# A change to a kernel

A Trainium2 kernel in raw Bass. Each change is traced through the code before it is run; then its result is given, and at the end why.

## The inputs

From the reference program:

~~~python
D_MODEL = 1024
BATCH = 1
SEQ = 512
DEPTH = 1
N_META = 16
ATT_HEADS = 8
ATT_HEAD_DIM = D_MODEL // 16
ATT_WIDTH = ATT_HEADS * ATT_HEAD_DIM
KV_LATENT = D_MODEL // 8
IDX_HEADS = 4
IDX_DIM = D_MODEL // 16
TOPK_MAX = 256
Q_BLOCK = 128
ML_HEADS = 4
ML_V_DIM = D_MODEL // 8
ML_QK_DIM = ML_V_DIM // 2
ML_WIDTH = ML_HEADS * ML_V_DIM
ML_CHUNK = 64
CONV_WIDTH = 4
GATE_SOFTCAP = 15.0
M_INIT = -1e30
D_FF = ((8 * D_MODEL // 3 + 255) // 256) * 256
LN_EPS = 1e-5
IN_SIZES = (ATT_WIDTH, KV_LATENT, IDX_HEADS * IDX_DIM, IDX_DIM, IDX_HEADS,
            2 * ML_HEADS * ML_QK_DIM, ML_WIDTH, ML_WIDTH, ML_HEADS, ML_HEADS)
D_IN = sum(IN_SIZES)
kernel_name = "hymba_dsa_mlstm_macaron_deepnorm"
_drawn_inputs = setup_inputs
def setup_inputs(seed: int = 0) -> dict:
    key = jax.random.key(seed)
    ks = jax.random.split(key, 24)
    beta = (8 * DEPTH) ** -0.25
    f32 = jnp.float32
    def nrm(k, shape, scale):
        return jax.random.normal(k, shape, f32) * scale
    return {
        "x": nrm(ks[0], (BATCH, SEQ, D_MODEL), 1.0),
        "meta_tokens": nrm(ks[1], (N_META, D_MODEL), 1.0),
        "ln1_g": 1.0 + nrm(ks[2], (DEPTH, D_MODEL), 0.02),
        "ln1_b": nrm(ks[3], (DEPTH, D_MODEL), 0.02),
        "ffn1_w_gate": nrm(ks[4], (DEPTH, D_MODEL, D_FF), D_MODEL ** -0.5),
        "ffn1_w_up": nrm(ks[5], (DEPTH, D_MODEL, D_FF), D_MODEL ** -0.5),
        "ffn1_w_down": nrm(ks[6], (DEPTH, D_FF, D_MODEL), D_FF ** -0.5 * beta),
        "w_in": nrm(ks[7], (DEPTH, D_MODEL, D_IN), D_MODEL ** -0.5),
        "w_uk": nrm(ks[8], (DEPTH, ATT_HEADS, ATT_HEAD_DIM, KV_LATENT), ATT_HEAD_DIM ** -0.5),
        "w_uv": nrm(ks[9], (DEPTH, ATT_HEADS, KV_LATENT, ATT_HEAD_DIM), KV_LATENT ** -0.5),
        "kv_norm_g": 1.0 + nrm(ks[10], (DEPTH, KV_LATENT), 0.02),
        "conv_w": nrm(ks[11], (DEPTH, CONV_WIDTH, 2 * ML_HEADS * ML_QK_DIM), CONV_WIDTH ** -0.5),
        "b_igate": nrm(ks[12], (DEPTH, ML_HEADS), 0.1),
        "b_fgate": jnp.linspace(3.0, 6.0, ML_HEADS, dtype=f32)[None, :] + nrm(ks[13], (DEPTH, ML_HEADS), 0.1),
        "ml_norm_g": 1.0 + nrm(ks[14], (DEPTH, ML_WIDTH), 0.02),
        "w_out": nrm(ks[15], (DEPTH, D_MODEL, D_MODEL), D_MODEL ** -0.5 * beta),
        "ln2_g": 1.0 + nrm(ks[16], (DEPTH, D_MODEL), 0.02),
        "ln2_b": nrm(ks[17], (DEPTH, D_MODEL), 0.02),
        "ffn2_w_gate": nrm(ks[18], (DEPTH, D_MODEL, D_FF), D_MODEL ** -0.5),
        "ffn2_w_up": nrm(ks[19], (DEPTH, D_MODEL, D_FF), D_MODEL ** -0.5),
        "ffn2_w_down": nrm(ks[20], (DEPTH, D_FF, D_MODEL), D_FF ** -0.5 * beta),
        "ln3_g": 1.0 + nrm(ks[21], (DEPTH, D_MODEL), 0.02),
        "ln3_b": nrm(ks[22], (DEPTH, D_MODEL), 0.02),
    }
def setup_inputs(seed=0):
    import zlib
    import numpy as np
    out = dict(_drawn_inputs(seed))
    spreads = {}
    factors = {'kv_norm_g': 8.0,
     'b_igate': 64.0,
     'ml_norm_g': 44.838,
     'ln2_g': 2.832,
     'ln2_b': 2.835,
     'ln3_g': 7.568,
     'ln3_b': 7.78}
    for name, (base, spread) in spreads.items():
        noise = np.random.default_rng([zlib.crc32(name.encode()), seed]).standard_normal(out[name].shape)
        drawn = base * np.exp(spread * noise) if base else spread * noise
        out[name] = __import__('jax').numpy.asarray(drawn.astype(out[name].dtype))
    for name, factor in factors.items():
        out[name] = (out[name] * factor).astype(out[name].dtype)
    return out
~~~

## The kernel

This version passes the check below. Parts that the changes do not touch are left out, as marked.

~~~python
from contextlib import ExitStack
import numpy as np
import concourse.bass as bass
from concourse import mybir
F32 = mybir.dt.float32
F32R = mybir.dt.float32r
ALU = mybir.AluOpType
ACT = mybir.ActivationFunctionType
AX = mybir.AxisListType
P = 128
D = 1024
KT = D // P
N_META = 16
SEQ = 512
T = N_META + SEQ
HT = T // 2
# ... lines 17 to 29 left out
START = [0] + [N_META + P * j for j in range(4)]
ROWS = [N_META] + [P] * 4
NT = len(START)
END = [s + r for s, r in zip(START, ROWS)]
# ... lines 34 to 38 left out
HALF_FT = FT // 2
HALF_SEQ = SEQ // 2
# ... lines 41 to 61 left out
WARM_START, WARM_NORM = 8, 20
# ... lines 63 to 71 left out
META_ROWS = 32
def build(nc, a, out):
    ctx = ExitStack()
    with ctx:
        def sb(name, shape, dt=F32, scope=ctx):
            return scope.enter_context(nc.sbuf_tensor(name, shape, dt))
        def sem(name):
            return ctx.enter_context(nc.semaphore(name))
        ps = ctx.enter_context(nc.psum_tensor("ps", [P, 8, 512], F32))
        def pair(b):
            return ps[:, b:b + 2, 0:HT]
        x = sb("x", [P, KT, T])
        wraw = sb("wraw", [P, 2, UW])
        whi = sb("whi", [P, 2, UW], F32R)
        wlo = sb("wlo", [P, 2, UW], F32R)
        sil = sb("sil", [P, 2, T])
        ht = sb("ht", [P, 2, T])
# ... lines 89 to 94 stand in the diff
        def flat(v, p):
            return v if p == 0 else v[:, N_META:T]
        def bank(b, p):
            return pair(b) if p == 0 else ps[:, b, :]
        def moving(v, p):
            if p == 0:
                return [(e, HT, v[:, e * HT:(e + 1) * HT]) for e in range(2)]
            return [(0, SEQ, v[:, N_META:T])]
        def halves(v):
            return v.rearrange("p (b n) -> p b n", b=2)
        def part(v, p, e):
            return v[:, e * HT:(e + 1) * HT] if p == 0 else v[:, N_META + e * HALF_SEQ:N_META + (e + 1) * HALF_SEQ]
        def part_bank(b, p, e):
            return ps[:, b + e, 0:(HT, HALF_SEQ)[p]]
        def parts(v, p):
            return halves(v) if p == 0 else halves(v[:, N_META:T])
        def part_banks(b, p):
            return ps[:, b:b + 2, 0:(HT, HALF_SEQ)[p]]
# ... lines 113 to 193 left out
        SC_OFF = [None] + [sum(END[1:j]) for j in range(1, NT)]
# ... lines 195 to 250 left out
        F = []
        for p in range(3):
            names = ["gate_done", "silu_done", "mul_done", "hh_done", "hl_done"] if p != 1 else []
            names += ["z_done"]
            if p != 2:
                names += ["sq_done", "sums_done", "zsum_done", "stats_done", "mu2_done", "var_done", "varc_done",
                          "sd_done", "rstd_done", "sub_done", "norm_done", "hi_done", "aff_done", "split_done", "part_done", "own_done"]
# ... lines 258 to 263 stand in the diff
        idx_done = sem("idx_done")
        relu_done = sem("relu_done")
        acc_done = sem("acc_done")
        idx_masked = sem("idx_masked")
        keep_ready = sem("keep_ready")
        bias_ready = sem("bias_ready")
# ... lines 270 to 344 left out
        out_pool = sem("out_pool")
        stored = sem("stored")
        def gain(q):
            return ps[:, (1, 7)[q % 2], :]
        def offset(q):
# ... lines 350 to 355 stand in the diff
        def filled(eng, use):
            if use % 2 == 0:
                eng.wait_ge(half_done, use // 2 + 1)
            else:
                eng.wait_ge(w_used, MIX0 + use // 2 + 1)
# ... lines 361 to 371 left out
        def _(sp):
# ... lines 373 to 375 left out
            def slot_free(u, first):
                if not first:
# ... lines 378 to 411 left out
            def ffn(p):
# ... lines 413 to 423 left out
                if p == 2:
                    sp.wait_ge(w_used, u0 + FT)
                    sp.dma_start(gb[:, 0, :], a["ln3_g"].broadcast_to([P, D])).then_inc(gb_in, 16)
                    sp.dma_start(gb[:, 1, :], a["ln3_b"].broadcast_to([P, D])).then_inc(gb_in, 16)
# ... lines 428 to 440 left out
            def load_mixer_params():
# ... lines 442 to 444 left out
                sp.dma_start(kvg[:, :], a["kv_norm_g"].broadcast_to([P, LAT])).then_inc(par_in, 16)
                sp.dma_start(bg[:, 0:4], a["b_igate"].broadcast_to([P, 4])).then_inc(par_in, 16)
                sp.dma_start(bg[:, 4:8], a["b_fgate"].broadcast_to([P, 4])).then_inc(par_in, 16)
# ... lines 448 to 459 left out
        def _(pool):
# ... lines 461 to 465 left out
            def constants():
# ... lines 467 to 469 left out
                pool.memset(mean_w[:, :], 1.0 / D).then_inc(const_ready, 1)
            def x_lo(k, hi_sem, n, done, p):
                pool.wait_ge(hi_sem, n)
                pool.tensor_tensor(flat(xl[:, k, :], p), flat(x[:, k, :], p), flat(xh[:, k, :], p).bitcast(F32), ALU.subtract)\
                    .then_inc(done, 1)
            def sums(p):
# ... lines 476 to 482 left out
                pool.memset(zsum, 0.0).then_inc(s["sums_done"], 1)
                pool.memset(ssum, 0.0).then_inc(s["sums_done"], 1)
                pool.wait_ge(s["sums_done"], 2)
                zs, ss = flat(zsum, p), flat(ssum, p)
                def add(m, sq_slot, n):
                    pool.wait_ge(s["z_done"], n)
                    pool.tensor_tensor(zs, zs, flat(x[:, m, :], p), ALU.add).then_inc(s["zsum_done"], 1)
                    pool.wait_ge(s["sq_done"], n)
                    pool.tensor_tensor(ss, ss, flat(sil[:, sq_slot, :], p), ALU.add).then_inc(s["sums_done"], 1)
                    pool.wait_ge(s["zsum_done"], n)
                    pool.wait_ge(s["sums_done"], n + 2)
# ... lines 494 to 509 left out
            def mixer():
# ... lines 511 to 548 left out
                def split_latents():
# ... lines 550 to 552 left out
                    pool.tensor_tensor(clo, cmat, chi.bitcast(F32), ALU.subtract).then_inc(c_lo, 1)
# ... lines 554 to 560 left out
                for i, row in enumerate((e_arg, lf_row)):
                    pool.wait_ge(parted_hi, i + 1)
                    pool.tensor_tensor(parted[32:36, i, N_META:T], row[:, N_META:T], parted[0:4, i, N_META:T].bitcast(F32),
                                       ALU.subtract).then_inc(parted_lo, 1)
# ... lines 565 to 598 left out
        def _(act):
# ... lines 600 to 604 left out
            def hi(u, s, width, late):
                act.wait_ge(raw_in[s], landed(u, s, late))
                act.wait_ge(w_used, u - 1)
                act.activation(whi[:, s, 0:width], wraw[:, s, 0:width], ACT.Copy).then_inc(w_hi, 1)
            def input_hi():
                def x_hi(k):
                    i = [k1 > k for _, k1 in X_LOADS].index(True)
                    act.wait_ge(x_in[i], 16)
                    act.activation(xh[:, k, :], x[:, k, :], ACT.Copy).then_inc(xin_hi, 1)
                def w_first(m):
                    act.wait_ge(first_in[m], 16)
                    act.activation(first_part(whi, m), first_part(wraw, m), ACT.Copy).then_inc(first_hi, 1)
# ... lines 617 to 623 left out
                act.activation(second_parts(whi), second_parts(wraw), ACT.Copy).then_inc(w_hi, 1)
# ... lines 625 to 627 left out
                act.activation(whi[:, 1, 0:HALF_W], wraw[:, 1, 0:HALF_W], ACT.Copy).then_inc(first_hi, 1)
                act.wait_ge(raw_in[1], 32)
                act.activation(whi[:, 1, HALF_W:UW], wraw[:, 1, HALF_W:UW], ACT.Copy).then_inc(w_hi, 1)
            def ffn(p):
                s, u0, late = F[p], UNIT0[p], p > 0
                def hidden(f):
                    act.wait_ge(s["gate_done"], GATE0[p] + f + 1)
                    act.activation(cols(sil[:, f, :], p), bank(4 * f, p), ACT.Silu).then_inc(s["silu_done"], 1)
                def combined_hi(r):
                    act.wait_ge(tsum_ready, 2 * p + r + 1)
                    act.activation(combined(r, p, 0), combined_raw(r, p), ACT.Copy).then_inc(tsum_hi, 1)
                def block_hi(i, g, b):
# ... lines 640 to 644 left out
                    done = (w_hi, 1) if b == 6 else (part_hi, 1)
                    act.activation(block_of(whi, b), block_source(g, b), ACT.Copy).then_inc(*done)
# ... lines 647 to 657 left out
                def gate_silu(i, t):
                    act.wait_ge(merged, count4(p, i, 0, 2 + 2 * t))
                    act.activation(flat(sil[:, t, :], p), flat(sil[:, t, :], p), ACT.Silu).then_inc(s["silu_done"], 1)
# ... lines 661 to 744 left out
            def last_rows(t):
                act.wait_ge(z_turned, KT + t)
                act.activation(zrow[:, 2 * t:2 * t + 2, D - P:D], ps[:, 5 + t, 0:HALF_SEQ].rearrange("p (j c) -> p j c", j=2),
                               ACT.Copy).then_inc(z_copied, 1)
                act.wait_ge(var3_done, t + 1)
                act.activation(sd3[:, 2 * t:2 * t + 2], mv3[:, 2 * t:2 * t + 2, 1], ACT.Sqrt).then_inc(sd3_done, 1)
            def copy_rows(m, e):
                act.wait_ge(z_turned, m + 1)
                act.activation(zrow[:, :, bass.ts(m, P)], ps[:, 4 + e, :].rearrange("p (j c) -> p j c", j=4), ACT.Copy)\
                    .then_inc(z_copied, 1)
            def square(p, m, e):
                s = F[p]
                act.wait_ge(s["z_done"], m + 1)
                act.wait_ge(s["sums_done"], m + 1)
                act.activation(flat(sil[:, e, :], p), flat(x[:, m, :], p), ACT.Square).then_inc(s["sq_done"], 1)
            def norm(p):
                s = F[p]
                for e in range(2):
                    act.wait_ge(s["z_done"], KT + e)
# ... lines 764 to 772 stand in the diff
                for k in range(KT):
                    act.wait_ge(s["norm_done"], k + 1)
                    if k == 0:
                        act.wait_ge(vec_in, 16)
                    g, b = vec[:, V_G[p] + k:V_G[p] + k + 1], vec[:, V_B[p] + k:V_B[p] + k + 1]
# ... lines 778 to 787 left out
            def proj_out(n, src, dst, func=ACT.Copy):
                filled(act, n)
                act.activation(dst, src, func).then_inc(proj_evac, 1)
            def mixer():
                for c in range(2):
                    proj_out(c, ps[:, 2 * c, :], qi[:, c, N_META:T])
                hi(MIX0 + 2, 0, UW, False)
                for n, (j0, j1) in ((2, (0, 4)), (3, (4, 5))):
                    filled(act, n)
                    src = ps[:, 4:6, :] if n == 2 else ps[:, 6, 0:256]
                    dst = cs[:, j0:j1, :].rearrange("p j n -> p (j n)")
                    act.activation(halves(dst) if n == 2 else dst, src, ACT.Copy)
                    tiles = src.rearrange("p b (j n) -> p (b j) n", n=256) if n == 2 else src.unsqueeze(1)
                    act.activation(ki2[:, j0:j1, :].rearrange("p j (e c) -> p j e c", e=2),
                                   tiles[:, :, S_KI:S_KI + 64].unsqueeze(2).broadcast_to([P, j1 - j0, 2, 64]), ACT.Copy)\
# ... lines 803 to 805 left out
                act.activation(crms[:, 1, :], crms[:, 0, :], ACT.Sqrt).then_inc(c_sd, 1)
                act.wait_ge(ki_turned, 1)
                act.activation(kit[:, 0:END[3]], ps[:, 4, 0:END[3]], ACT.Copy)
                act.activation(kit[:, END[3]:T], ps[:, 5, 0:P], ACT.Copy).then_inc(ki_ready, 1)
                proj_out(4, ps[:, 0, :], qa[:, 0, N_META:T])
                for k in range(4 * (NT - 1)):
# ... lines 812 to 816 left out
                    dst = like_keys(sil[0:ROWS[j], k % 2, 0:END[j]], END[j])
                    act.activation(dst, src, ACT.Relu).then_inc(relu_done, 1)
# ... lines 819 to 825 left out
                act.activation(ct[:, END[3]:T], ps[:, 5, 0:P], ACT.Copy).then_inc(ct_ready, 1)
                act.activation(chi[:, :, :], cmat, ACT.Copy).then_inc(c_hi, 1)
                hi(MIX0 + 4, 0, UW, False)
                act.wait_ge(pad_ready, 3)
                act.activation(picks[:, :], wt_flat[0:36, 0:6 * P], ACT.Copy).then_inc(picks_ready, 1)
# ... lines 831 to 835 left out
                for i, row in enumerate((e_arg, lf_row)):
                    act.wait_ge(arg_ready, 1)
                    act.wait_ge(picks_ready, 2)
                    act.activation(parted[0:4, i, N_META:T], row[:, N_META:T], ACT.Copy).then_inc(parted_hi, 1)
# ... lines 840 to 865 left out
                def copy_num(j):
                    for c, b in ((0, 4), (1, 7)):
                        act.wait_ge(num_done, 2 * (j - 1) + c + 1)
                        act.activation(nums[:, c::2, j - 1, :], ps[:, b, 0:2 * VW].rearrange("p (h v) -> p h v", h=2),
                                       ACT.Copy).then_inc(num_copied, 1)
# ... lines 871 to 873 left out
                act.activation(tok[:, :, 0:4], tt[:, :, 0, 0:4], ACT.Copy, scale=-1.0).then_inc(tok_ready, 1)
# ... lines 875 to 901 left out
                for h in range(QL_DVE, ATT_H):
                    act.wait_ge(ql_done, h + 1)
                    act.activation(ql[:, h, N_META:T], ps[:, 4 + h % 4, :], ACT.Copy).then_inc(ql_ready, 1)
# ... lines 905 to 909 left out
            def mlstm_sd():
                act.wait_ge(ml_var, 1)
                act.activation(mls[:, 0, :], mls[:, 0, :], ACT.Sqrt).then_inc(ml_sd, 1)
            def mlstm_hi(h):
                act.wait_ge(yml_ready, h + 1)
                act.activation(xh[:, 4 + h, N_META:T], yml(h), ACT.Copy).then_inc(yml_hi, 1)
            def attention():
# ... lines 917 to 928 left out
                def weights_hi(G, tiles):
                    for i in tiles:
                        t = TP0[G] + i
                        R = META_ROWS if i == 0 else P
# ... lines 933 to 935 left out
                        act.activation(pt_h[t % 2][0:R, :], ps[0:R, t % 2, :], ACT.Copy).then_inc(pt_hi, 1)
                late, turned_late = None, None
                for G in range(GROUPS + 1):
# ... lines 939 to 949 left out
                    if G >= 1:
# ... lines 951 to 954 left out
                        act.activation(olt[g], ps[:, 3, :], ACT.Copy).then_inc(ol_ready, 1)
# ... lines 956 to 962 left out
            def att_hi(j):
                act.wait_ge(yt_turned, j)
                act.activation(xh[:, 0:4, START[j]:END[j]], ps[:, 2, :].rearrange("p (c r) -> p c r", c=4),
                               ACT.Copy).then_inc(ya_hi, 1)
# ... lines 967 to 975 left out
            for q in SHARED_ROWS:
                act.wait_ge(centred, q + 1)
                v = half_row(zrow, q)
                act.activation(v, v, ACT.Copy, scale=rstd3[:, q // 2:q // 2 + 1]).then_inc(scaled, 1)
        @block.tensor
        def _(pe):
# ... lines 982 to 996 left out
            def ffn(p):
                s, u0 = F[p], UNIT0[p]
                def low_ready(k):
                    if p == 0:
                        pe.wait_ge(x_split, k + 1)
                    elif k >= KT - OWN_LO:
                        pe.wait_ge(F[1]["own_done"], k - (KT - OWN_LO) + 1)
                    else:
                        pe.wait_ge(F[1]["split_done"], k + 1)
# ... lines 1006 to 1009 left out
                def first_passes(k, ms, passes):
                    if 2 in passes:
                        low_ready(k)
                    else:
                        pe.wait_ge(xin_hi if p == 0 else F[1]["hi_done"], k + 1)
# ... lines 1015 to 1060 left out
                def quad(i, g, first=False):
# ... lines 1062 to 1067 left out
                    def tokens(r):
# ... lines 1069 to 1080 left out
                    product(2, 4 * g + 2, tokens(0), True).then_inc(part_used, 1)
                    weights(3)
                    pe.wait_ge(snapped, count4(p, i, g, 1))
                    product(3, 4 * g, tokens(1), False).then_inc(part_used, 1)
                    weights(4)
                    product(4, 4 * g + 3, tokens(2), True).then_inc(part_used, 1)
# ... lines 1087 to 1091 left out
                    product(6, 4 * g, tokens(3), False).then_inc(w_used, 1)
# ... lines 1093 to 1105 left out
                def down(m, b, u):
                    for half in range(2):
                        pe.wait_ge(w_lo, u + (half + 1))
                        for k in range(HALF_FT):
                            kk = half * HALF_FT + k
                            if isinstance(m, int) and m == 0:
                                pe.wait_ge(s["hl_done"], HID0[p] + kk + 1)
                            mm = down_product(half, k, kk, b)
# ... lines 1114 to 1116 left out
                def turn_z(m, b, n):
                    pe.wait_ge(s["z_done"], n)
                    if not (isinstance(m, int) and m == 0):
                        pe.wait_ge(z_copied, m)
                    for j in range(4):
                        mm = pe.transpose(ps[:, b, j * P:(j + 1) * P], ht[:, b - 4, START[j + 1]:END[j + 1]], ident[:, :])
# ... lines 1123 to 1125 left out
                with pe.Fori(1, KT // 2 - 1) as i:
                    for e in range(2):
                        pe.wait_ge(s["z_done"], 2 * i + (e - 1))
                        down(2 * i + e, 2 * e, 4 * i + (u0 + FT + 2 * e))
                pe.wait_ge(s["z_done"], KT - 3)
                down(KT - 2, 0, u0 + FT + 2 * (KT - 2))
                pe.wait_ge(s["z_done"], KT - 2)
# ... lines 1133 to 1136 left out
            def first_down_by_tokens(u):
                for e, half, k0, k1 in ((0, 0, 0, HALF_FT), (1, 0, 0, 4), (0, 1, 0, HALF_FT), (1, 0, 4, HALF_FT),
                                        (1, 1, 0, HALF_FT)):
                    pe.wait_ge(w_lo, u + (half + 1))
                    for k in range(k0, k1):
                        kk = half * HALF_FT + k
                        w_h, w_l = whi[:, half, k * P:(k + 1) * P], wlo[:, half, k * P:(k + 1) * P]
                        a_h, a_l = part(hh[:, place_of(kk), :], 0, e), part(hl[:, kk, :], 0, e)
                        dst = part_bank(2, 0, e)
                        pe.matmul(dst, w_h, a_h, start=(kk == 0), stop=False)
# ... lines 1147 to 1153 stand in the diff
                        mm.then_inc(w_used, 1)
            def last_out_by_tokens():
                s = (MIX0 + MIX_UNITS - 1) % 2
                for e in range(2):
                    tokens = slice(N_META + e * HALF_SEQ, N_META + (e + 1) * HALF_SEQ)
                    for k in range(KT):
                        w_h, w_l = whi[:, s, k * 256 + P:(k + 1) * 256], wlo[:, s, k * 256 + P:(k + 1) * 256]
                        dst = part_bank(0, 1, e)
                        pe.matmul(dst, w_h, xh[:, k, tokens], start=(k == 0), stop=False)
# ... lines 1163 to 1169 stand in the diff
                def turn_half(t):
                    pe.wait_ge(s["z_done"], KT + t)
                    for j in (2 * t, 2 * t + 1):
                        mm = pe.transpose(ps[:, 5 + t, (j % 2) * P:(j % 2 + 1) * P], ht[:, 1, START[j + 1]:END[j + 1]],
                                          ident[:, :])
                    mm.then_inc(z_turned, 1)
                for t in range(2):
                    t0 = N_META + t * HALF_SEQ
                    for half in range(2):
                        pe.wait_ge(w_lo, u + (half + 1))
                        for k in range(HALF_FT):
                            kk = half * HALF_FT + k
                            w_h, w_l = whi[:, half, k * P:(k + 1) * P], wlo[:, half, k * P:(k + 1) * P]
                            a_h, a_l = hh[:, place_of(kk), t0:t0 + HALF_SEQ], hl[:, kk, t0:t0 + HALF_SEQ]
                            pe.matmul(ps[:, 2 + t, 0:HALF_SEQ], w_h, a_h, start=(kk == 0), stop=False)
                            pe.matmul(ps[:, 2 + t, 0:HALF_SEQ], w_l, a_h, start=False, stop=False)
                            mm = pe.matmul(ps[:, 2 + t, 0:HALF_SEQ], w_h, a_l, start=False, stop=(kk == FT - 1))
                            if t == 1 and kk == 2:
# ... lines 1188 to 1190 left out
                        elif half == 1:
                            mm.then_inc(s["gate_done"], 1)
                        else:
                            turn_z(KT - 2, 4, KT - 1)
                turn_half(1)
# ... lines 1196 to 1210 stand in the diff
                    mm = split_product(u % 2, k * 256 + mc * P, k, 2 * (use % 2), k == 0, k == KT - 1, X, p)
                mm.then_inc(w_used if use % 2 else half_done, 1)
            def by_token(dst, j, w_h, w_l, low_slot=None):
                t0 = START[j]
                for passes in ((0, 1), (2,)) if low_slot is not None else ((0, 1, 2),):
                    if 2 in passes and low_slot is not None:
                        pe.wait_ge(w_lo, low_slot + 1)
                    for k in range(KT):
                        v_h, v_l = xh[:, k, t0:t0 + P], xl[:, k, t0:t0 + P]
                        for n, (v, w) in enumerate(((v_h, w_h(k)), (v_l, w_h(k)), (v_h, w_l(k)))):
                            if n in passes:
                                mm = pe.matmul(dst, v, w, start=(k == 0 and n == 0), stop=(k == KT - 1 and n == 2))
# ... lines 1223 to 1243 left out
            def mixer():
                s = MIX0 % 2
                pe.wait_ge(w_lo, MIX0 + 1)
                for k, passes in skewed():
                    if passes == (0, 1):
                        pe.wait_ge(F[0]["hi_done"], k + 1)
                    elif k < KT - OWN_LO:
                        pe.wait_ge(F[0]["split_done"], k + 1)
                    else:
                        pe.wait_ge(F[0]["own_done"], k - (KT - OWN_LO) + 1)
# ... lines 1254 to 1273 left out
                for k in range(4 * (NT - 1)):
# ... lines 1275 to 1284 left out
                    if k % 2 == 1:
                        kk = k // 2
# ... lines 1287 to 1293 left out
                for j in range(NT):
                    dst = ps[:, 4, START[j]:END[j]] if j < 4 else ps[:, 5, 0:P]
# ... lines 1296 to 1299 left out
                for j in range(NT):
                    dst = ps[0:36, 6, START[j]:END[j]] if j < 4 else ps[0:36, 7, 0:P]
# ... lines 1302 to 1352 left out
            def out_product(n, c, ks, first):
                m = 2 * (n - N_PROJ) + c
                s = (MIX0 + n) % 2
                if first:
                    pe.wait_ge(w_lo, MIX0 + n + 1)
                    if m >= 4:
                        pe.wait_ge(F[1]["z_done"], m - 3)
# ... lines 1360 to 1451 left out
            def attention():
# ... lines 1453 to 1543 left out
                pe.wait_ge(yml_lo, ML_H)
                pe.wait_ge(s_masked, ATT_H * (NT - 1))
                out_product(N_PROJ, 0, MLSTM_K, True)
                project(late)
                out_product(N_PROJ, 1, MLSTM_K, True)
# ... lines 1549 to 1559 stand in the diff
            n_dv = [0]
            def link(ins):
                n_dv[0] += 1
                ins.then_inc(dv, 1)
                dve.wait_ge(dv, n_dv[0])
            def lo(u, s, width):
                dve.wait_ge(w_hi, u + 1)
                dve.tensor_tensor(wlo[:, s, 0:width], wraw[:, s, 0:width], whi[:, s, 0:width].bitcast(F32), ALU.subtract)\
                    .then_inc(w_lo, 1)
            def second_gate_up_lo(m):
                c = slice(m * HALF_W, (m + 1) * HALF_W)
                dve.wait_ge(w_hi, UNIT0[2] + 2)
                dve.tensor_tensor(wlo[:, 1, c], wraw[:, 1, c], whi[:, 1, c].bitcast(F32), ALU.subtract)\
                    .then_inc(w_lo if m else first_lo, 1)
            def inputs():
                def first_low(m):
                    dve.wait_ge(first_hi, m + 1)
                    dve.tensor_tensor(first_part(wlo, m), first_part(wraw, m), first_part(whi, m).bitcast(F32), ALU.subtract)\
                        .then_inc(first_lo, 1)
                def x_low(k):
                    dve.wait_ge(xin_hi, k + 1)
                    dve.tensor_tensor(xl[:, k, :], x[:, k, :], xh[:, k, :].bitcast(F32), ALU.subtract).then_inc(x_split, 1)
# ... lines 1582 to 1588 left out
                dve.tensor_tensor(second_parts(wlo), second_parts(wraw), second_parts(whi).bitcast(F32), ALU.subtract)\
# ... lines 1590 to 1593 left out
                dve.tensor_tensor(wlo[:, 1, 0:HALF_W], wraw[:, 1, 0:HALF_W], whi[:, 1, 0:HALF_W].bitcast(F32), ALU.subtract)\
# ... lines 1595 to 1598 left out
            def residual(p, m, b, c):
# ... lines 1600 to 1606 left out
                dve.scalar_tensor_tensor(ht[:, b // 2, N_META:T] if p == 2 else z, bank(b, p), c, z, ALU.mult, ALU.add)\
                    .then_inc(F[p]["z_done"], 1)
            def ffn(p):
# ... lines 1610 to 1615 left out
                def combine_tokens():
                    def made(r, x0, x1):
                        dve.tensor_tensor(combined_raw(r, p), x0, x1, ALU.subtract).then_inc(tsum_ready, 1)
# ... lines 1619 to 1622 left out
                    if p == 2:
                        dve.wait_ge(F[1]["aff_done"], KT)
# ... lines 1625 to 1634 left out
                def block_lo(i, g, b):
# ... lines 1636 to 1639 left out
                    done = (w_lo, 1) if b == 6 else (part_lo, 1)
                    dve.tensor_tensor(block_of(wlo, b), block_source(g, b), block_of(whi, b).bitcast(F32), ALU.subtract)\
                        .then_inc(*done)
                def combine_weights(i, g, n):
# ... lines 1644 to 1649 left out
                    dve.tensor_tensor(wsum(n), x0, x1, ALU.subtract if n else ALU.add).then_inc(wsum_ready, 1)
                def merge(i, g, t, e, b, n, snaps):
# ... lines 1652 to 1657 left out
                    dve.tensor_tensor(v, ps[:, 4 * g + b, 0:(HT, HALF_SEQ)[p // 2]], v, ALU.add).then_inc(merged, 1)
# ... lines 1659 to 1762 left out
            def norm_rows():
                def last_residual(t):
                    if t == 0:
                        dve.wait_ge(F[2]["gate_done"], GATE0[2] + 3)
# ... lines 1767 to 1770 left out
                    dve.scalar_tensor_tensor(ht[:, 1, w], ps[:, 2 + t, 0:HALF_SEQ], 0.5 / ALPHA, x[:, KT - 1, w],
                                             ALU.mult, ALU.add).then_inc(F[2]["z_done"], 1)
                def variance(t):
                    dve.wait_ge(z_copied, KT + t)
                    for j in (2 * t, 2 * t + 1):
                        dve.bn_stats(bst3[:, j, bass.ts(KT - 1, 6)], zrow[:, j, D - P:D]).then_inc(bst3_done, 1)
                    dve.wait_ge(bst3_done, 4 * (KT - 1) + 2 * (t + 1))
                    for j in (2 * t, 2 * t + 1):
                        ins = dve.bn_aggr(mv3[:, j, :], bst3[:, j, :])
                    link(ins)
                    v = mv3[:, 2 * t:2 * t + 2, 1]
                    dve.tensor_scalar(v, v, EPS / ALPHA ** 2, None, ALU.add).then_inc(var3_done, 1)
                def inverse(t):
                    dve.wait_ge(sd3_done, t + 1)
                    dve.reciprocal(rstd3[:, 2 * t:2 * t + 2], sd3[:, 2 * t:2 * t + 2]).then_inc(rstd3_done, 1)
                def centre(q):
                    v = half_row(zrow, q)
                    dve.scalar_tensor_tensor(v, v, mv3[:, q // 2, 0:1], gain(q), ALU.subtract, ALU.mult).then_inc(centred, 1)
# ... lines 1789 to 1797 left out
                variance(0)
# ... lines 1799 to 1809 left out
                variance(1)
# ... lines 1811 to 1817 left out
            def norm(p):
                s = F[p]
                eps = EPS / ALPHA ** 2
                n_sub = [0]
                def last_residual(e):
                    if e == 0:
                        dve.wait_ge(s["part_done"], 1)
                    else:
                        dve.wait_ge(w_used, MIX0 if p == 0 else MIX0 + MIX_UNITS)
                    z = part(x[:, KT - 1, :], p, e)
# ... lines 1828 to 1842 stand in the diff
                def scale(z, rstd):
# ... lines 1844 to 1871 stand in the diff
                    n = n_sub[0]
                    if k + 1 < KT:
                        centre(parts(x[:, k + 1, :], p), part_banks(4, p))
                    dve.wait_ge(s["sub_done"], n)
                    z = parts(x[:, k, :], p)
# ... lines 1877 to 1881 left out
                for q in range(KT - OWN_LO, KT):
                    b = vec[:, V_B[p] + q:V_B[p] + q + 1]
                    dve.wait_ge(s["hi_done"], q + 1)
                    dve.scalar_tensor_tensor(flat(xl[:, q, :], p), flat(x[:, q, :], p), b,
                                             flat(xh[:, q, :], p).bitcast(F32), ALU.add, ALU.subtract)                        .then_inc(s["own_done"], 1)
            def index_scores():
# ... lines 1888 to 1890 left out
                dve.tensor_tensor(gate[:, :, :], cs[:, :, S_IF:S_IF + 8], bg[:, :].unsqueeze(1).broadcast_to([P, NT, 8]), ALU.add)\
# ... lines 1892 to 1900 left out
                link(dve.reciprocal(crms[:, 0, :], crms[:, 1, :]))
                link(dve.tensor_tensor(cmat, cmat, crms[:, 0, :].unsqueeze(2).broadcast_to([P, NT, LAT]), ALU.mult))
                dve.tensor_tensor(cmat, cmat, kvg[:, :].unsqueeze(1).broadcast_to([P, NT, LAT]), ALU.mult).then_inc(c_ready, 1)
                for k in range(4 * (NT - 1)):
                    j, h = 1 + k // 4, k % 4
                    dst = sc[:, SC_OFF[j]:SC_OFF[j] + END[j]]
                    dve.wait_ge(relu_done, k + 1)
                    src = sil[:, k % 2, 0:END[j]]
                    if h == 0:
                        dve.tensor_scalar(dst, src, wi[:, j, 0:1], None, ALU.mult).then_inc(acc_done, 1)
                    else:
                        dve.wait_ge(acc_done, k)
                        dve.scalar_tensor_tensor(dst, src, wi[:, j, h:h + 1], dst, ALU.mult, ALU.add).then_inc(acc_done, 1)
# ... lines 1914 to 1932 left out
            def gate_rows():
# ... lines 1934 to 1953 left out
                dve.scalar_tensor_tensor(em_out, b_row, -1.0, m_row, ALU.mult, ALU.subtract).then_inc(row_ready, 1)
# ... lines 1955 to 1967 left out
            def decayed_queries():
                dve.wait_ge(esp_ready, 2)
                for c in range(2):
                    dve.wait_ge(qk_ready, c + 1)
                    dve.tensor_tensor(qs[:, c, :], qk[:, c, N_META:T], esp[:, c, :], ALU.mult).then_inc(qs_ready, 1)
            def decayed_keys():
                for i in range(4):
                    R = ROWS[i]
# ... lines 1976 to 2005 left out
            def mlstm_norm():
# ... lines 2007 to 2025 left out
                for h in range(QL_DVE):
                    dve.wait_ge(ql_done, h + 1)
                    dve.tensor_copy(ql[:, h, N_META:T], ps[:, 4 + h % 4, :]).then_inc(ql_own, 1)
# ... lines 2029 to 2044 left out
            def attention():
                def masked(k):
# ... lines 2047 to 2053 left out
                    dst, msk = (like_keys(v, n) for v in (sbuf[k % 4][:, 0:n], sc[:, SC_OFF[j]:SC_OFF[j] + n]))
                    dve.tensor_tensor_reduce(dst, keys(P, n, 4 + 2 * (k % 2)), msk, -ATT_SCALE, 3.0e38, ALU.add, ALU.min,
                                             nmax[:, j, h:h + 1]).then_inc(s_masked, 1)
                def normalise(j):
# ... lines 2058 to 2062 left out
                    dve.tensor_tensor(yatt.rearrange("p (h d) -> p h d", h=ATT_H),
                                      ps[:, 2, :].rearrange("p (h d) -> p h d", h=ATT_H),
                                      rinv[:, j, :].unsqueeze(2).broadcast_to([P, ATT_H, ATT_D]), ALU.mult).then_inc(y_ready, 1)
                def att_lo(j):
                    dve.wait_ge(ya_hi, j)
                    dve.tensor_tensor(xl[:, 0:4, START[j]:END[j]], ps[:, 2, :].rearrange("p (c r) -> p c r", c=4),
                                      xh[:, 0:4, START[j]:END[j]].bitcast(F32), ALU.subtract).then_inc(ya_lo, 1)
# ... lines 2070 to 2147 left out
def laid_out(inputs):
    v = {name: np.asarray(inputs[name]) for name in inputs}
    t = {name: v[name] for name in _INS}
    tokens = np.concatenate([v["meta_tokens"], v["x"][0]], axis=0)
# ... lines 2152 to 2176 left out
~~~

## The check

Each version is built for the chip and then run in the instruction-level simulator with its race detector on. The run must end, and the outputs must be finite and agree with the reference within bounds. A version can fail by a data race, a semaphore race, a deadlock, NaN or inf, wrong values, a read of memory that it has not written, or a refusal by the build. The simulator fills memory that was never written with NaN and refuses most reads of bytes that still belong to an earlier tile.

## Change 1, to the kernel above

~~~diff
--- before.py
+++ after.py
@@ -89,6 +89,7 @@
         ident = sb("ident", [P, P])
         mean_w = sb("mean_w", [P, P])
         vec = sb("vec", [P, NV])
+        stat = sb("stat", [P, 2, 16])
         zsum, ssum = ht[:, 0, :], ht[:, 1, :]
         def cols(v, p):
             return halves(v) if p == 0 else v[:, N_META:T]
@@ -258,6 +259,7 @@
             F.append({n: sem(f"{n}{p}") for n in names if not (p == 2 and n in HIDDEN_SEMS)})
         F[2].update({n: F[0][n] for n in HIDDEN_SEMS})
         half_done = sem("half_done")
+        stat_spread = sem("stat_spread")
         proj_evac = sem("proj_evac")
         par_in = sem("par_in")
         pad_ready = sem("pad_ready")
@@ -350,6 +352,15 @@
             return ps[:, (0, 4)[q % 2], :]
         def half_row(v, q):
             return v[:, q // 2, (q % 2) * 512:(q % 2 + 1) * 512]
+        def stat_tiles(p, e):
+            R = (HT // 3, P)[p]
+            t0 = e * HT if p == 0 else N_META + e * HALF_SEQ
+            return [(i, R, slice(t0 + i * R, t0 + (i + 1) * R)) for i in range(3 - p)]
+        def token_sums(p, e, v):
+            c = 8 * e + (3 - p) * v
+            return ps[0:(HT // 3, P)[p], 1 + 2 * p, c:c + 3 - p]
+        def token_stat(p, e, v):
+            return stat[0:(HT // 3, P)[p], e, 4 * v:4 * v + 3 - p]
         block = ctx.enter_context(nc.Block())
         def landed(u, s, late):
             return 16 * u + (32 - 16 * s + (16 if late and s else 0))
@@ -764,9 +775,10 @@
                     act.wait_ge(s["sums_done"], KT)
                     act.activation(part(sil[:, 1, :], p, e), part(x[:, KT - 1, :], p, e), ACT.Square).then_inc(s["sq_done"], 1)
                     act.wait_ge(s["stats_done"], 2 * e + 1)
-                    act.activation(part(sil[:, 0, :], p, e), part_bank(4, p, e), ACT.Square).then_inc(s["mu2_done"], 1)
+                    act.activation(token_stat(p, e, 0), token_sums(p, e, 0), ACT.Copy).then_inc(s["mu2_done"], 1)
+                    act.activation(token_stat(p, e, 1), token_sums(p, e, 0), ACT.Square).then_inc(s["mu2_done"], 1)
                     act.wait_ge(s["varc_done"], e + 1)
-                    act.activation(part(sil[:, 1, :], p, e), part_bank(6, p, e), ACT.Sqrt).then_inc(s["sd_done"], 1)
+                    act.activation(token_stat(p, e, 3), token_stat(p, e, 2), ACT.Sqrt).then_inc(s["sd_done"], 1)
                     if p == 0 and e == 0:
                         hi(MIX0, 0, UW, False)
                 hi(MIX0 + 1 if p == 0 else UNIT0[2] + 1, 1, UW, True)
@@ -1147,7 +1159,13 @@
                         pe.matmul(dst, w_l, a_h, start=False, stop=False)
                         mm = pe.matmul(dst, w_h, a_l, start=False, stop=(kk == FT - 1))
                         if (e, kk) == (1, 7):
-                            stats(0, 0)
+                            early_sums(0, 0)
+                            last_sums(0, 0)
+                        if (e, kk) == (1, 10):
+                            spread_stat(0, 0, 0)
+                        if (e, kk) == (1, 17):
+                            spread_stat(0, 0, 1)
+                            early_sums(0, 1)
                     if (e, half) == (0, 1):
                         mm.then_inc(F[0]["part_done"], 1)
                     elif e == 1 and k1 == HALF_FT:
@@ -1163,7 +1181,10 @@
                         pe.matmul(dst, w_l, xh[:, k, tokens], start=False, stop=False)
                         mm = pe.matmul(dst, w_h, xl[:, k, tokens], start=False, stop=(k == KT - 1))
                         if (e, k) == (1, 4):
-                            stats(1, 0)
+                            early_sums(1, 0)
+                            last_sums(1, 0)
+                        if (e, k) == (1, 6):
+                            early_sums(1, 1)
                     mm.then_inc(w_used if e else F[1]["part_done"], 1)
             def down_by_tokens(u, turn_z):
                 s = F[2]
@@ -1196,15 +1217,41 @@
             def keep_warm(n):
                 for _ in range(n):
                     pe.matmul(ps[:, 0, 0:P], mean_w[:, :], mean_w[:, :], start=True, stop=True)
-            def stats(p, e):
+            def sum_tiles(p, e, v, w, first):
+                for i, R, tokens in stat_tiles(p, e):
+                    mm = pe.matmul(token_sums(p, e, v)[:, i:i + 1], w[:, tokens], mean_w[:, 0:1], start=first, stop=True,
+                                   skip_group_check=not first)
+                return mm
+            def early_sums(p, e):
+                pe.wait_ge(F[p]["sums_done"], KT + 1)
+                for v, w in enumerate((zsum, ssum)):
+                    sum_tiles(p, e, v, w, True)
+            def last_sums(p, e):
                 s = F[p]
-                pe.wait_ge(s["sums_done"], KT + 1)
-                for b, v in ((4, zsum), (6, ssum)):
-                    pe.matmul(part_bank(b, p, e), mean_w[:, :], part(v, p, e), start=True, stop=False)
-                    done, last = ("z_done", x[:, KT - 1, :]) if b == 4 else ("sq_done", sil[:, 1, :])
+                for v, (done, w) in enumerate((("z_done", x[:, KT - 1, :]), ("sq_done", sil[:, 1, :]))):
                     pe.wait_ge(s[done], KT + e)
-                    pe.matmul(part_bank(b, p, e), mean_w[:, :], part(last, p, e), start=False, stop=True)\
-                        .then_inc(s["stats_done"], 1)
+                    sum_tiles(p, e, v, w, False).then_inc(s["stats_done"], 1)
+            def spread_stat(p, e, v):
+                if v == 0:
+                    pe.wait_ge(F[p]["mu2_done"], 2 * e + 1)
+                else:
+                    pe.wait_ge(F[p]["rstd_done"], e + 1)
+                for i, R, _ in stat_tiles(p, e):
+                    mm = pe.matmul(ps[:, 4 + 2 * v + e, i * R:(i + 1) * R],
+                                   token_stat(p, e, 2 * v)[:, i:i + 1].broadcast_to([R, P]), ident[0:R, 0:R],
+                                   start=True, stop=True)
+                mm.then_inc(stat_spread, 1)
+            def finish_stats(p):
+                if p == 1:
+                    spread_stat(p, 0, 0)
+                last_sums(p, 1)
+                if p == 1:
+                    spread_stat(p, 0, 1)
+                keep_warm(3)
+                spread_stat(p, 1, 0)
+                keep_warm(5)
+                spread_stat(p, 1, 1)
+                keep_warm(WARM_NORM - 12)
             def by_feature(n, use, mc, p=0):
                 u = MIX0 + n
                 for k in range(KT):
@@ -1549,11 +1596,9 @@
                 turn_y(late)
                 out_product(N_PROJ + 1, 0, MLSTM_K, True)
             ffn(0)
-            stats(0, 1)
-            keep_warm(WARM_NORM)
+            finish_stats(0)
             mixer()
-            stats(1, 1)
-            keep_warm(WARM_NORM)
+            finish_stats(1)
             ffn(2)
         @block.vector
         def _(dve):
@@ -1828,15 +1873,15 @@
                     dve.scalar_tensor_tensor(z, part_bank(2 if p == 0 else 0, p, e), 0.5 / ALPHA if p == 0 else 1.0 / ALPHA, z,
                                              ALU.mult, ALU.add).then_inc(s["z_done"], 1)
                 def variance(e):
-                    var = part_bank(6, p, e)
+                    var = token_stat(p, e, 2)
                     dve.wait_ge(s["stats_done"], 2 * e + 2)
-                    dve.wait_ge(s["mu2_done"], e + 1)
-                    dve.tensor_tensor(var, var, part(sil[:, 0, :], p, e), ALU.subtract).then_inc(s["var_done"], 1)
+                    dve.wait_ge(s["mu2_done"], 2 * e + 2)
+                    dve.tensor_tensor(var, token_sums(p, e, 1), token_stat(p, e, 1), ALU.subtract).then_inc(s["var_done"], 1)
                     dve.wait_ge(s["var_done"], e + 1)
                     dve.tensor_scalar(var, var, eps, eps, ALU.add, ALU.max).then_inc(s["varc_done"], 1)
                 def inverse(e):
                     dve.wait_ge(s["sd_done"], e + 1)
-                    dve.reciprocal(part_bank(6, p, e), part(sil[:, 1, :], p, e)).then_inc(s["rstd_done"], 1)
+                    dve.reciprocal(token_stat(p, e, 2), token_stat(p, e, 3)).then_inc(s["rstd_done"], 1)
                 def centre(z, mean):
                     dve.tensor_tensor(z, z, mean, ALU.subtract).then_inc(s["sub_done"], 1)
                     n_sub[0] += 1
@@ -1844,28 +1889,30 @@
                     dve.wait_ge(s["sub_done"], n_sub[0])
                     return dve.tensor_tensor(z, z, rstd, ALU.mult)
                 def half_centres(e, ks):
+                    dve.wait_ge(stat_spread, 4 * p + 2 * e + 1)
                     for k in ks:
                         centre(part(x[:, k, :], p, e), part_bank(4, p, e))
                 def half_scales(e):
-                    dve.wait_ge(s["rstd_done"], e + 1)
+                    dve.wait_ge(stat_spread, 4 * p + 2 * e + 2)
                     for k in range(early):
                         ins = scale(part(x[:, k, :], p, e), part_bank(6, p, e))
                         if e == 1:
                             ins.then_inc(s["norm_done"], 1)
-                early = 3 if p == 0 else 1
+                early = 3 if p == 0 else 2
                 last_residual(0)
-                variance(0)
-                half_centres(0, range(early))
                 if p == 1:
                     last_residual(1)
+                variance(0)
                 inverse(0)
-                half_scales(0)
+                half_centres(0, range(early))
                 if p == 0:
+                    half_scales(0)
                     last_residual(1)
                 variance(1)
-                half_centres(1, range(min(early, 2)))
                 inverse(1)
-                half_centres(1, range(2, early))
+                if p == 1:
+                    half_scales(0)
+                half_centres(1, range(early))
                 half_scales(1)
                 centre(parts(x[:, early, :], p), part_banks(4, p))
                 for k in range(early, KT):
~~~

### Trace

1. Hunks in order.
- New SBUF tensor `stat` [128, 2, 16], fp32, 128 bytes per partition.
- New semaphore `stat_spread`.
- Helpers `stat_tiles`, `token_sums` (PSUM bank `1 + 2 * p`, columns from `8 * e + (3 - p) * v`) and `token_stat` (`stat` columns from `4 * v`).
- ACT `norm`: Copy and Square of `token_sums(p, e, 0)` into `stat`, two increments of `mu2_done`. Sqrt now runs inside `stat`.
- PE `first_down_by_tokens`: `stats(0, 0)` becomes `early_sums`, `last_sums` and two `spread_stat` calls, then `early_sums(0, 1)`.
- PE `last_out_by_tokens`: `early_sums(1, 0)`, `last_sums(1, 0)`, `early_sums(1, 1)`.
- PE: `stats` is replaced by `sum_tiles`, `early_sums`, `last_sums`, `spread_stat` (banks 4 to 7) and `finish_stats`.
- PE main sequence calls `finish_stats`.
- DVE `variance` and `inverse` work in `stat`, and `variance` reads `token_sums(p, e, 1)`.
- DVE `half_centres` and `half_scales` wait on `stat_spread`. The call order changes, and `early` is 2 for p = 1.

2. Shapes. T = 528 and HT = 264. For p = 0, R = 88 with three tiles, in bank 1. For e = 0, v = 0 takes columns 0 to 2 and v = 1 takes 3 to 5; for e = 1 they are 8 to 10 and 11 to 13. For p = 1, R = 128 with two tiles, in bank 3, at columns 0-1, 2-3, 8-9 and 10-11. The highest `stat` column is 4·3 + 2 = 14, inside 16. Three tiles of 88 cover 264 tokens and two of 128 cover 256. Every index is in range.

3. Accumulation flags. The matmul line has `start=first`. `early_sums` calls `sum_tiles(p, e, v, w, True)` for both v, so every early matmul is a start. `last_sums` passes `False` and is meant to add the last feature tile onto the early sum. Does the early sum survive? The Trainium skill, "PSUM — Partial Sum Buffer", states that a first matmul clears the written-bits of the whole 2 KiB bank on the quadrants it writes and leaves the data alone. It also states that a matmul without that flag overwrites where the bit is clear.

4. Run p = 0, e = 0 in bank 1, partitions 0 to 87 (quadrants 0 to 2 for every matmul).
- Column 0: clears the bank's bits, writes, sets column 0.
- Column 1: clears column 0's bit, sets column 1.
- Columns 2, 3 and 4 follow the same way.
- Column 5: clears column 4's bit, and only column 5 stays set.
`last_sums(0, 0)` then writes columns 0, 1 and 2 from `x[:, KT - 1, :]` with their bits clear. Each one overwrites. Columns 3 and 4 from `sil[:, 1, :]` overwrite too. Column 5 alone accumulates.

5. Consequence. The mean in columns 0 to 2 becomes the sum over features 896 to 1023 only, times 1/1024. The second moment in columns 3 and 4 likewise covers 128 of 1024 features, about one eighth of the true value. For e = 1 the six starts at columns 8 to 13 leave only column 13 set. For p = 1 only column 3, then column 11, accumulates. So tokens 0 to 175 of each p = 0 half get a variance about 8 times too small and an inverse deviation about 2.8 times too large. This happens on every schedule.

6. Is the result finite? `dve.tensor_scalar(var, var, eps, eps, ALU.add, ALU.max)` floors the variance at eps before Sqrt and the reciprocal. The partial second moment far exceeds the squared partial mean. The normalised rows are scaled by about 2.8, and later norms bound the growth. The values stay finite and wrong.

7. The builder. The non-start matmuls carry `skip_group_check=not first`, which names a check on groups. The starts carry `start=True, stop=True`, complete groups. What the build does beyond that is not in the printed lines. Operands: in `sum_tiles` the stationary `w[:, tokens]` is [128, R] in SBUF, the moving `mean_w[:, 0:1]` is [128, 1], and the output is [R, 1] in PSUM from partition 0. In `spread_stat` both operands start at SBUF partition 0 with R rows, and the output has 128 partitions and R columns. `variance` takes one PSUM input only. The zero-step stationary operand is new, and the Trainium skill does not say whether it is refused.

8. Bank 1 between engines for p = 0, e = 0. ACT reads after `act.wait_ge(s["stats_done"], 1)`, which fires on the last v = 0 matmul of `last_sums`. PE then waits `sq_done >= 8`. ACT issued that Square before its `stats_done` wait, so PE can write columns 3 to 5 while ACT reads columns 0 to 2. Nothing orders these two: ACT does not wait for `stats_done` 2, and PE does not wait for `mu2_done` there. The Trainium skill, "PSUM — Partial Sum Buffer", says different columns of one bank and quadrant still collide. This is a real bank conflict that depends on overlap. The bytes are disjoint, so it rests on the detector working by bank.

9. The other bank 1 accesses. DVE reads columns 3 to 5 after `mu2_done >= 2`, so it follows both ACT reads. `early_sums(0, 1)` comes after `spread_stat(0, 0, 1)`, which waits `rstd_done >= 1`, and that lies behind `variance(0)`; this is closed. For p = 1, `early_sums(1, 1)` writes bank 3 columns 8 to 11 at k = 6 with no wait on `mu2_done` or `var_done`. That is a second possible conflict, again on disjoint bytes. Earlier users of banks 1 and 3 sit in lines left out.

10. `stat_spread` counts. For p = 0 the PE order is (0,0,0) → 1, (0,0,1) → 2, (0,1,0) → 3, (0,1,1) → 4. The DVE waits are 1, 2, 3, 4. For p = 1 the increments give 5 to 8, and the waits `4 + 2e + 1` and `4 + 2e + 2` give 5, 6, 7, 8. One engine increments, and matmuls complete in program order. The counts match.

11. `mu2_done`: ACT alone increments it, two per e. PE waits 2e + 1 (the Copy) and DVE waits 2e + 2 (the Square). `stat` columns 0, 4, 8 and 12 onward are written by Copy, Square, `variance` and Sqrt before their readers. The reciprocal's overwrite of v = 2 waits `sd_done`.

12. Deadlock. For p = 0, the PE waits at kk = 10 and kk = 17 need ACT's Copy and DVE's `inverse(0)`, which precede `last_residual(1)` and need only `part_done`. For p = 1, DVE runs `last_residual(1)` first, needing `w_used` at the end of `last_out_by_tokens`. PE inside that loop waits only on `z_done` 8 and `sq_done` 8, both from e = 0. ACT's `hi(MIX0, 0, ...)` waits `w_used >= MIX0 - 1`, which the e = 1, half 0 chunk supplies at k = 10, right after `spread_stat(0, 0, 0)`. No cycle appears.

13. Weighing. The lost accumulation in steps 4 and 5 is certain on every schedule, because `start=first` marks all six early matmuls and the simulator follows the written-bits. The bank conflicts of steps 8 and 9 would stop the run earlier if they were reported, but they touch disjoint bytes and are possible rather than certain. The forecast is finite, wrong outputs, with a reported bank conflict as the second candidate.

Verdict before the run: it gives wrong values (chance of passing: 4 in 100).

### Result

The version failed with a data race.

~~~text
PsumBankConflict: PSUM bank conflict (core 0): Activation READ(ps) and the earlier PE WRITE(ps) both use PSUM bank 1, partitions 0-31, and nothing orders them: the earlier instruction is PE instruction #2906 and engine Activation is only synchronized with PE instructions through #2903.
Prior Instruction I-3363 :  PE Matmult out=[dt.float32@ps_set+517:[[4096, 88], [1, 1]]] in=[dt.float32@mean_w_set:[[128, 128], [1, 1]], dt.float32@sil_set+704:[[1056, 128], [1, 88]]] start_tensor_calc=False stop_tensor_calc=True tile_size=(128, 128) tile_position=(0, 0)  update:S[stats_done0]++1
Current Instruction I-944 : ACT Activation wait:S[stats_done0]>=1 out=[dt.float32@stat_set:[[32, 88], [1, 3]]] in=[dt.float32@ps_set+512:[[4096, 88], [1, 3]], 0, 1, 0] func=ActivationFunctionType.Copy  update:S[mu2_done0]++1
~~~

## Trying a fix

Step 8 found it: ACT's Copy, counted through #2903 by `stats_done0` >= 1, meets PE #2906 at `ps`+517, bank 1. Order ACT after both sums, PE's second half after `var_done` (step 9), and close each column's group at once (step 4).

~~~diff
--- before.py
+++ after.py
@@ -775,5 +775,5 @@
                     act.wait_ge(s["sums_done"], KT)
                     act.activation(part(sil[:, 1, :], p, e), part(x[:, KT - 1, :], p, e), ACT.Square).then_inc(s["sq_done"], 1)
-                    act.wait_ge(s["stats_done"], 2 * e + 1)
+                    act.wait_ge(s["stats_done"], 2 * e + 2)
                     act.activation(token_stat(p, e, 0), token_sums(p, e, 0), ACT.Copy).then_inc(s["mu2_done"], 1)
                     act.activation(token_stat(p, e, 1), token_sums(p, e, 0), ACT.Square).then_inc(s["mu2_done"], 1)
@@ -1160,5 +1160,4 @@
                         mm = pe.matmul(dst, w_h, a_l, start=False, stop=(kk == FT - 1))
                         if (e, kk) == (1, 7):
-                            early_sums(0, 0)
                             last_sums(0, 0)
                         if (e, kk) == (1, 10):
@@ -1166,5 +1165,4 @@
                         if (e, kk) == (1, 17):
                             spread_stat(0, 0, 1)
-                            early_sums(0, 1)
                     if (e, half) == (0, 1):
                         mm.then_inc(F[0]["part_done"], 1)
@@ -1182,8 +1180,5 @@
                         mm = pe.matmul(dst, w_h, xl[:, k, tokens], start=False, stop=(k == KT - 1))
                         if (e, k) == (1, 4):
-                            early_sums(1, 0)
                             last_sums(1, 0)
-                        if (e, k) == (1, 6):
-                            early_sums(1, 1)
                     mm.then_inc(w_used if e else F[1]["part_done"], 1)
             def down_by_tokens(u, turn_z):
@@ -1218,18 +1213,19 @@
                 for _ in range(n):
                     pe.matmul(ps[:, 0, 0:P], mean_w[:, :], mean_w[:, :], start=True, stop=True)
-            def sum_tiles(p, e, v, w, first):
+            def sum_tiles(p, e, v, total, last):
                 for i, R, tokens in stat_tiles(p, e):
-                    mm = pe.matmul(token_sums(p, e, v)[:, i:i + 1], w[:, tokens], mean_w[:, 0:1], start=first, stop=True,
-                                   skip_group_check=not first)
+                    dst = token_sums(p, e, v)[:, i:i + 1]
+                    pe.matmul(dst, total[:, tokens], mean_w[:, 0:1], start=True, stop=False)
+                    mm = pe.matmul(dst, last[:, tokens], mean_w[:, 0:1], start=False, stop=True)
                 return mm
-            def early_sums(p, e):
-                pe.wait_ge(F[p]["sums_done"], KT + 1)
-                for v, w in enumerate((zsum, ssum)):
-                    sum_tiles(p, e, v, w, True)
             def last_sums(p, e):
                 s = F[p]
-                for v, (done, w) in enumerate((("z_done", x[:, KT - 1, :]), ("sq_done", sil[:, 1, :]))):
+                pe.wait_ge(s["sums_done"], KT + 1)
+                if e == 1:
+                    pe.wait_ge(s["var_done"], 1)
+                for v, (done, total, last) in enumerate((("z_done", zsum, x[:, KT - 1, :]),
+                                                         ("sq_done", ssum, sil[:, 1, :]))):
                     pe.wait_ge(s[done], KT + e)
-                    sum_tiles(p, e, v, w, False).then_inc(s["stats_done"], 1)
+                    sum_tiles(p, e, v, total, last).then_inc(s["stats_done"], 1)
             def spread_stat(p, e, v):
                 if v == 0:
~~~

ACT now reads a bank only after both sums of its half, and the second half's sums follow `variance(0)`, which follows both ACT reads. Each column adds its two products before another start clears bits. The `var_done` wait lies outside `last_out_by_tokens`, so `last_residual(1)` can release `variance(0)`; no cycle appears. The remaining risks are the zero-step operand of `spread_stat`, left-out users of banks 1 and 3, and accuracy. A pass is the likelier end. Chance of passing: 80 in 100.

The patched version passed the check.

The run confirms that the patched version passes; it was not run on a chip. The patch cures the fault. ACT's Copy no longer overlaps the second-moment matmuls, and the second half's early sums are given up; for p = 0 the `var_done` wait repeats order that `rstd_done` supplies. A `mu2_done` wait before the v = 1 matmuls would also order the pair. No run tested the `var_done` or grouping hunk alone.

## Why change 1 failed

The deciding rule is in the message and in the Trainium skill, "PSUM — Partial Sum Buffer", which agree: two engines on one bank and quadrant must be ordered, even on disjoint columns. A chip is harmed whenever the accesses overlap, with a collision error and mostly wrong reads. Before the change ACT had the same wait of `2 * e + 1`, but the two sums lay in separate banks, `4 + e` and `6 + e`.

The trace in hindsight. Step 8 found the reported pair; step 13 ranked it wrongly: "they touch disjoint bytes and are possible rather than certain". That assumed a report needs shared bytes or overlap in time. Step 8 had already shown that no wait joins the two. The missing order holds on every schedule and is met at the first norm, while wrong values are judged only after the run ends. Step 8's "depends on overlap" is true of the chip only.

Steps 4 and 5 recount correctly, but no run showed their effect: the failing version stopped earlier, and the patched version closes each column's group at once. Step 9 names `early_sums(1, 1)` but not `last_sums(1, 1)`, which also writes bank 3 before any wait on `var_done` or on the second `mu2_done`; the patched version orders it. Steps 8 and 9 also leave out that step 8's pair recurs in the second half of p = 0 and in both halves of p = 1, where ACT's wait of `2 * e + 1` again covers only the first sum; the wait of `2 * e + 2` orders all four.

Step 12 has three slips. The `w_used` increment hangs on the `mm` issued before `spread_stat(0, 0, 0)`, not "right after" it. PE in `last_out_by_tokens` also waits on `sums_done`. For p = 0, ACT's Copy and `variance(0)` do not "need only `part_done`": they also wait on `stats_done`, which PE raises at kk = 7, before the waits at kk = 10 and 17. None of these creates a cycle.

To carry over. When a change packs results that had separate PSUM banks into one bank, check that each other engine's access is ordered, before or after, against every matmul into that bank and quadrant, whatever the columns. A pair that no chain of waits orders is met during the run and ranks above a value error that is seen only at the end.
